# A change to a kernel

A Trainium2 kernel in Tile for eight cores. Each change is traced through the code before it is run; then its result is given, and at the end why.

## The inputs

From the reference program:

~~~python
D_MODEL = 1024
BATCH = 1
SEQ = 512
DEPTH = 1
CHUNK = 64
MIX_WIDTH = D_MODEL
ATTN_WIDTH = MIX_WIDTH // 2
ATTN_HEAD_DIM = 64
ATTN_HEADS = ATTN_WIDTH // ATTN_HEAD_DIM
ATTN_KV_HEADS = max(1, ATTN_HEADS // 4)
ATTN_GROUP = ATTN_HEADS // ATTN_KV_HEADS
WINDOW = 128
WIN_CHUNKS = WINDOW // CHUNK
DN_WIDTH = MIX_WIDTH - ATTN_WIDTH
DN_HEAD_DIM = 128
DN_HEADS = DN_WIDTH // DN_HEAD_DIM
DN_CONV_WIDTH = 4
N_EXPERTS = 32
TOP_K = 4
D_FF = D_MODEL
SWIGLU_LIMIT = 7.0
SWIGLU_ALPHA = 1.702
MOE_BLOCK = 128
NORM_EPS = 1e-6
IN_SIZES = (ATTN_HEADS * ATTN_HEAD_DIM, ATTN_KV_HEADS * ATTN_HEAD_DIM, ATTN_KV_HEADS * ATTN_HEAD_DIM,
            DN_WIDTH, DN_WIDTH, DN_WIDTH, DN_WIDTH, DN_HEADS, DN_HEADS)
IN_WIDTH = sum(IN_SIZES)
IN_SPLITS = tuple(int(s) for s in np.cumsum(IN_SIZES)[:-1])
kernel_name = "hybrid_swa_sink_gdn_moe_block"
~~~

The reference program's inputs, by name, type and shape, before any split over the cores:

~~~text
x: bfloat16 [1, 512, 1024]
norm_mix_w: bfloat16 [1, 1024]
w_in: bfloat16 [1, 1024, 2824]
attn_q_norm_w: bfloat16 [1, 64]
attn_k_norm_w: bfloat16 [1, 64]
attn_sinks: bfloat16 [1, 8]
dn_conv_w: bfloat16 [1, 4, 1536]
dn_a_log: bfloat16 [1, 4]
dn_dt_bias: bfloat16 [1, 4]
dn_out_norm_w: bfloat16 [1, 128]
w_out: bfloat16 [1, 1024, 1024]
norm_ffn_w: bfloat16 [1, 1024]
router_w: bfloat16 [1, 1024, 32]
router_b: bfloat16 [1, 32]
expert_w_gate_up: bfloat16 [1, 32, 1024, 2048]
expert_b_gate_up: bfloat16 [1, 32, 2048]
expert_w_down: bfloat16 [1, 32, 1024, 1024]
expert_b_down: bfloat16 [1, 32, 1024]
~~~

## The kernel

This version passes the check below. Parts that the changes do not touch are left out, as marked.

~~~python
from concourse import mybir, bass
BF = mybir.dt.bfloat16
F = mybir.dt.float32
I32 = mybir.dt.int32
A = mybir.AluOpType
AF = mybir.ActivationFunctionType
X = mybir.AxisListType.X
E8 = ("core_a", "core_b", "hbm")
RG = [list(range(8))]
EPS = 1e-6
C = 128
def input_shard_spec():
    return {
        "expert_w_gate_up": (None, E8, None, None),
        "expert_w_down": (None, E8, None, None),
        "expert_b_gate_up": (None, E8, None),
    }
class Arena:
    def __init__(self, pool, limit):
        self.pool, self.limit, self.held, self.names = pool, limit, [], {}
    def __call__(self, name, shape, dtype, s, e):
        if name in self.names:
            return self.pool.tile(shape, dtype, name=name, tag=name, offset=self.names[name])
        n = 1
        for d in shape[1:]:
            n *= d
        size = -(-n * mybir.dt.size(dtype) // 32) * 32
        self.place(name, size, s, e)
        return self.pool.tile(shape, dtype, name=name, tag=name, offset=self.names[name])
    def place(self, name, size, s, e):
        off = 0
        for o, z, s2, e2 in sorted(self.held):
            if s2 <= e and s <= e2 and o < off + size and off < o + z:
                off = o + z
        assert off + size <= self.limit, (name, off, size, [(q, sum(h[1] for h in self.held if h[2] <= q <= h[3])) for q in range(s, e + 1)])
        self.held.append((off, size, s, e))
        self.names[name] = off
def kernel(tc, ins, outs):
    nc = tc.nc
    V, S, G, T, P = nc.vector, nc.scalar, nc.gpsimd, nc.tensor, nc.sync
# ... lines 41 to 44 left out
    E = mybir.EngineType
    SYNC = mybir.DependencyInfo(mybir.DependencyClass.Sync, mybir.DependencyReason.DATA)
    def merge(gens, until=None):
        while gens:
            for g in list(gens):
                try:
                    next(g)
                except StopIteration:
                    gens.remove(g)
                    if g is until:
                        return
    with tc.sbuf_pool(name="sb", bufs=1) as pool, tc.psum_pool(name="pp", bufs=8) as pp:
        al = Arena(pool, 207 * 1024)
        def ps(dt=F):
            return pp.tile([128, 512] if dt == F else [128, 1024], dt, name="ps", tag="ps")
        spans = {"w00": (0, 60), "w01": (0, 60), "w10": (0, 60), "w11": (0, 52), "w20": (0, 52),
                 "w21": (30, 52), "w02": (30, 60), "w12": (30, 60), "w22": (30, 60)}
        for nm, (s0, e0) in spans.items():
            al.place(nm, 16384, s0, e0)
        for nm, kb, s0 in (
            [("acc", 8, 40), ("S1", 4, 40), ("Sg", 4, 40)]
            + [("y%d_" % e, 2, 40) for e in range(4)]
            + [("sgt%d" % e, 1, 40) for e in range(4)]
            + [("xe0", 2, 40), ("xe1", 2, 40), ("act0", 2, 50), ("act1", 2, 50), ("act2", 2, 50), ("act3", 2, 50), ("ga0", 2, 50), ("ga1", 2, 50), ("eex", 2, 50), ("up", 2, 50)]
        ):
# ... lines 70 to 72 left out
        W = al("W", [128, 8, 648], BF, 0, 10)
# ... lines 74 to 93 left out
        S.dma_start(out=wmix[:], in_=ins["norm_mix_w"][0].rearrange("(p k) -> p k", k=8))
        hd = ap_ // 2
        hf = ap_ % 2
        S.dma_start(out=cw[:, 0:128], in_=cwv[:, bass.ds(hd * 128 + 512, 128)])
        S.dma_start(out=cw[:, 128:256], in_=cwv[:, bass.ds(hd * 128, 128)])
        S.dma_start(out=cw[:, 256:320], in_=cwv[:, bass.ds(hd * 128 + hf * 64 + 1024, 64)])
        S.dma_start(out=cw[:, 320:384], in_=cwv[:, bass.ds(hd * 128 + (1 - hf) * 64 + 1024, 64)])
# ... lines 101 to 106 left out
        P.dma_start(out=W[:, :, 392:520], in_=wv[:, :, bass.ds(hd * 128 + 768, 128)])
        P.dma_start(out=W[:, :, 520:584], in_=wv[:, :, bass.ds(hd * 128 + hf * 64 + 1792, 64)])
        P.dma_start(out=W[:, :, 584:648], in_=wv[:, :, bass.ds(hd * 128 + (1 - hf) * 64 + 1792, 64)])
        P.dma_start(out=W[:, :, 0:64], in_=wv[:, :, bass.ds(sp * 64, 64)])
        P.dma_start(out=W[:, :, 64:128], in_=wv[:, :, bass.ds((sp // 4) * 64 + 512, 64)])
        P.dma_start(out=W[:, :, 256:264], in_=wv[:, :, 2816:2824])
        P.dma_start(out=W[:, :, 128:192], in_=wv[:, :, bass.ds((sp // 4) * 64 + 640, 64)])
        P.dma_start(out=W[:, :, 192:256], in_=wv[:, :, bass.ds(hd * 128 + hf * 64 + 2304, 64)])
        P.dma_start(out=par[:, 0:1], in_=ins["dn_a_log"][0, bass.ds(hd, 1)].partition_broadcast(128))
        P.dma_start(out=par[:, 1:2], in_=ins["dn_dt_bias"][0, bass.ds(hd, 1)].partition_broadcast(128))
        P.dma_start(out=wqk2[:, 0:1], in_=ins["attn_q_norm_w"][0].unsqueeze(1))
        P.dma_start(out=wqk2[:, 1:2], in_=ins["attn_k_norm_w"][0].unsqueeze(1))
        P.dma_start(out=sinks[:], in_=ins["attn_sinks"][0, bass.ds(sp, 1)].partition_broadcast(128))
        P.dma_start(out=onw[:], in_=ins["dn_out_norm_w"][0, bass.ds(hf * 64, 64)].partition_broadcast(128))
        wov = ins["w_out"][0]
        P.dma_start(out=wo[0:64, :, :], in_=wov[0:512, :].rearrange("(r p) n -> p r n", p=64))
        P.dma_start(out=wo[64:128, :, :], in_=wov[512:1024, :].rearrange("(r p) n -> p r n", p=64))
        P.dma_start(out=wr[:], in_=ins["router_w"][0].rearrange("(p k) n -> p k n", k=8))
        P.dma_start(out=wffk[:], in_=ins["norm_ffn_w"][0].rearrange("(p k) -> p k", k=8))
        P.dma_start(out=wffn[:], in_=ins["norm_ffn_w"][0].partition_broadcast(64))
        P.dma_start(out=rb[:], in_=ins["router_b"][0].partition_broadcast(64))
        P.dma_start(out=xo[:], in_=x[0, bass.ds(sp * 64, 64), :])
        P.dma_start(out=bdn[:], in_=ins["expert_b_down"][0])
        P.dma_start(out=bcol[:], in_=ins["expert_b_gate_up"][0].rearrange("e (a p m) -> p (e a) m", a=2, m=8))
        wgu_d, wd_d = ins["expert_w_gate_up"], ins["expert_w_down"]
        wt = {}
        late = ((0, 2), (3, 0), (3, 1), (1, 2), (2, 2), (3, 2))
        def load_w(e, j, after=None):
            wt[e, j] = w = al(("w00", "w01", "w10")[j] if e == 3 else "w%d%d" % (e, j), [128, 8, 1024], BF, 0, 0)
            src = (
                wgu_d[0, e].rearrange("(p k) n -> p k n", k=8)[:, :, j * 1024 : (j + 1) * 1024]
                if j < 2
                else wd_d[0, e].rearrange("(p k) n -> p k n", k=8)
            )
            n = 8 if (e, j) in late else 4
            for q in range(0, 8, n):
                d = P.dma_start(out=w[:, q : q + n, :], in_=src[:, q : q + n, :])
                if after is not None:
                    tc.add_manual_dep(d.ins, after.ins.name, SYNC)
# ... lines 146 to 164 left out
        tk = al("tk", [128, 4, 2], BF, 0, 60)
        iota1 = al("iota1", [128, C], BF, 0, 60)
        V.memset(onesb[:], 1.0)
        V.memset(wz[:], 0.0)
        V.memset(epst[:], EPS)
        V.memset(neg[:], -1e30)
        G.affine_select(out=identb[:], in_=onesb[:], pattern=[[-1, 128]], compare_op=A.is_equal, fill=0.0, base=0, channel_multiplier=1)
        V.memset(onesf[:], 1.0)
        G.affine_select(out=identf[:], in_=onesf[:], pattern=[[-1, 128]], compare_op=A.is_equal, fill=0.0, base=0, channel_multiplier=1)
        G.affine_select(out=sel4[:], in_=onesb[0:4, :].unsqueeze(1).to_broadcast([4, 4, 128]),
                        pattern=[[-1, 4], [0, 128]], compare_op=A.is_equal, fill=0.0, base=0, channel_multiplier=1)
        pads = [al("pad%d" % g, [128, 516], BF, 0, 19) for g in range(3)]
        for g in range(3):
# ... lines 178 to 181 left out
        def late_consts():
            G.affine_select(out=trib[:], in_=onesb[:], pattern=[[1, 128]], compare_op=A.is_gt, fill=0.0, base=0, channel_multiplier=-1)
            for i, n in enumerate((2, 8, 32)):
                b3 = blk[:, i, :].rearrange("p (a b) -> p a b", b=n)
                o3 = onesb[:].rearrange("p (a b) -> p a b", b=n)
                G.affine_select(out=b3, in_=o3, pattern=[[-n, 128 // n], [0, n]], compare_op=A.is_ge, fill=0.0, base=0, channel_multiplier=1)
                G.affine_select(out=b3, in_=b3, pattern=[[n, 128 // n], [0, n]], compare_op=A.is_ge, fill=0.0, base=n - 1, channel_multiplier=-1)
            G.iota(iota_i[:], pattern=[[1, C]], base=1, channel_multiplier=0)
            G.tensor_copy(iota1[:], iota_i[:])
            G.memset(selt[:], 0.0)
            G.iota(tk_i[:, :, 0], pattern=[[0, 4]], base=0, channel_multiplier=4)
# ... lines 193 to 198 left out
        def rsq(o, i, n):
            p = o.shape[0]
            S.activation(o, i, AF.Ln, scale=1.0 / n, bias=epst[0:p, :])
            S.activation(o, o, AF.Exp, scale=-0.5)
        def warm(n):
            pw_ = ps()
            for _ in range(n):
                T.matmul(pw_[:], lhsT=onesb[:], rhs=wz[:], start=True, stop=True)
        def fl(ap):
            return ap.rearrange("p t c -> p (t c)")
        def bc(col4, n):
            return col4.unsqueeze(2).to_broadcast([col4.shape[0], 4, n])
        man = tc.manual_schedule(engines={E.PE, E.Activation, E.DVE, E.Pool})
        man.__enter__()
        vp = nc.vector.partition_id()
# ... lines 214 to 223 left out
        def wscale(eng, c0, c1):
            eng.tensor_tensor(Wp[:, :, c0:c1], W[:, :, c0:c1], wmix[:].unsqueeze(2).to_broadcast([128, 8, c1 - c0]), A.mult)
        pts = []
        for t in range(4):
            pt = ps(BF)
            pts.append(pt)
            for k in range(8):
                T.transpose(pt[:, 128 * k : 128 * (k + 1)], xk[:, t, k, :], identb[:])
        def evac(eng, t):
            eng(xT[:, :, 128 * t : 128 * (t + 1)], pts[t][:].rearrange("p (k f) -> p k f", k=8))
        def ssq(t):
            if t != 1:
                S.activation(junk[:], x_sb[:, t, :], AF.Square, accum_out=ss[:, t : t + 1])
            else:
                V.scalar_tensor_tensor(out=junk2[:], in0=x_sb[:, t, :], scalar=1.0, in1=x_sb[:, t, :], op0=A.mult, op1=A.mult, accum_out=ss[:, t : t + 1])
        ssq(0)
        evac(V.tensor_copy, 0)
        ssq(1)
        evac(S.copy, 1)
        ssq(2)
        evac(V.tensor_copy, 2)
# ... lines 245 to 253 left out
        def rowbc(dst, cols, mask=None):
            for t in range(4):
                d = dst[:, 128 * t : 128 * (t + 1)]
                T.matmul(d, lhsT=cols[:, t : t + 1].to_broadcast([128, 128]), rhs=identf[:], start=True, stop=mask is None)
                if mask is not None:
                    T.matmul(d, lhsT=identb[:], rhs=mask[:], start=False, stop=True)
        diag = al("diag", [128, 3, 4, 128], BF, 0, 19)
        pcs = []
        for j in range(4):
            pc = ps()
            pcs.append(pc)
            T.matmul(pc[:, 0:384], lhsT=sel4[:, j, :], rhs=cw[:], start=True, stop=True)
        for j in range(4):
# ... lines 267 to 270 left out
        def proj(g):
            c0 = 264 + 128 * g
            pg = ps()
            pgs.append(pg)
            for k in range(8):
                T.matmul(pg[:], lhsT=Wp[:, k, c0 : c0 + 128], rhs=xT[:, k, :], start=(k == 0), stop=(k == 7))
        def pad_(g):
            V.tensor_tensor(pads[g][:, 3:515], pgs[g][:], Rb[:], A.mult)
        def conv(g):
            pc = ps()
            for j in range(4):
                T.matmul(pc[:], lhsT=diag[:, g, j, :], rhs=pads[g][:, j : j + 512], start=(j == 0), stop=(j == 3))
            S.activation(fT[g][:], pc[:], AF.Silu)
# ... lines 284 to 291 left out
        def attn_norm(t):
            qk = tok[:, t, 0:128]
            sqa = al("sqa%d" % (t % 2), [128, 128], F, 10, 29)
            s2 = ssa[:, 2 * t : 2 * t + 2]
            V.tensor_tensor(sqa[:], qk, qk, A.mult)
            V.tensor_reduce(s2, sqa[:].rearrange("p (a d) -> p a d", a=2), axis=X, op=A.add)
            rsq(s2, s2, 64)
            V.tensor_tensor(qkn[:, t, :].rearrange("p (a d) -> p a d", a=2), qk.rearrange("p (a d) -> p a d", a=2), s2.unsqueeze(2).to_broadcast([128, 2, 64]), A.mult)
        def attn_tr(t):
            if t % 2 == 0:
                aps.append(ps())
            pq = aps[-1]
            c = 128 * (t % 2)
            T.transpose(pq[0:64, c : c + 128], qkn[:, t, 0:64], identf[:])
            T.transpose(pq[0:64, 256 + c : 384 + c], qkn[:, t, 64:128], identf[:])
            if t % 2:
                hl = slice(128 * (t - 1), 128 * (t + 1))
                V.tensor_scalar(aq[:, hl], pq[0:64, 0:256], wqk[:], None, A.mult)
                S.copy(ak[:, hl], pq[0:64, 256:512])
        def tokp(t):
            pt = ps()
            for k in range(8):
                lh = xT[:, k, 128 * t : 128 * (t + 1)]
                T.matmul(pt[:, 0:264], lhsT=lh, rhs=Wp[:, k, 0:264], start=(k == 0), stop=(k == 7), skip_group_check=True)
                if k < 7:
                    T.matmul(pt[:, 0:128], lhsT=lh, rhs=wlo[:, k, :], start=False, stop=False, skip_group_check=True)
                if k == 6:
                    lh7 = xT[:, 7, 128 * t : 128 * (t + 1)]
                    T.matmul(pt[:, 0:128], lhsT=lh7, rhs=wlo[:, 7, :], start=False, stop=False, skip_group_check=True)
            S.activation(tok[:, t, :], pt[:, 0:264], AF.Copy, scale=rs[:, t : t + 1])
        pr = ps()
        proj(0)
        rowbc(pr, rs)
        S.copy(Rb[:], pr[:])
        proj(1)
        pad_(0)
# ... lines 328 to 363 left out
        for t in range(4):
            tl = slice(128 * t, 128 * (t + 1))
            T.transpose(pk[:, tl], kT[:, tl], identb[:])
            T.transpose(pv[:, tl], vT[:, tl], identb[:])
# ... lines 368 to 386 left out
        def decay():
            for t in range(4):
                tl = slice(128 * t, 128 * (t + 1))
                T.matmul(pkk[:, tl], lhsT=kT[:, tl], rhs=kT[:, tl], start=True, stop=True)
                T.matmul(pqk[:, tl], lhsT=kT[:, tl], rhs=qT[:, tl], start=True, stop=True)
            y = al("y", [128, 2, 4], F, 10, 29)
            y1 = al("y1", [128, 2, 4], F, 10, 29)
            V.tensor_scalar(y[:, 0, :], tok[:, :, bass.ds(vh + 256, 1)].rearrange("p t o -> p (t o)"), -1.0, None, A.mult)
            V.tensor_scalar(y[:, 1, :], tok[:, :, bass.ds(vh + 260, 1)].rearrange("p t o -> p (t o)"), par3[:, 1:2], None, A.add)
            V.scalar_tensor_tensor(out=y1[:], in0=y[:], scalar=-1.0, in1=y[:], op0=A.mult, op1=A.min)
            S.activation(y1[:], y1[:], AF.Exp)
            S.activation(y1[:], y1[:], AF.Ln, bias=1.0)
            warm(3)
            yield
            warm(7)
            V.scalar_tensor_tensor(out=y1[:], in0=y[:], scalar=0.0, in1=y1[:], op0=A.max, op1=A.add)
            pG = ps()
            T.matmul(pG[:, 0:4], lhsT=trile[:], rhs=y1[:, 1, :], start=True, stop=True)
            T.matmul(pG[:, 4:8], lhsT=onesf[:], rhs=y1[:, 1, :], start=True, stop=True)
            tmp = al("tmp", [128, 3, 4], F, 10, 29)
            V.scalar_tensor_tensor(out=tmp[:, 0, :], in0=lnn[:, 0:4], scalar=-0.5, in1=y1[:, 0, :], op0=A.mult, op1=A.subtract)
            V.tensor_scalar(tmp[:, 1, :], lnn[:, 4:8], -0.5, -2.4260151319598084, A.mult, A.add)
            V.tensor_scalar(tmp[:, 2, :], lnn[:, 0:4], -0.5, None, A.mult)
            V.tensor_scalar(lnb, y1[:, 0, :], -1.0, None, A.mult)
            yield
            nA = par3[:, 2:3]
            warm(3)
            V.scalar_tensor_tensor(out=rowA, in0=pG[:, 0:4], scalar=nA, in1=tmp[:, 0, :], op0=A.mult, op1=A.add)
            V.scalar_tensor_tensor(out=colS, in0=pG[:, 0:4], scalar=par3[:, 0:1], in1=tmp[:, 2, :], op0=A.mult, op1=A.add)
            V.scalar_tensor_tensor(out=rowQ, in0=pG[:, 0:4], scalar=nA, in1=tmp[:, 1, :], op0=A.mult, op1=A.add)
            V.tensor_scalar(Gt, pG[:, 4:8], nA, None, A.mult)
            V.tensor_tensor(kend, colS, Gt, A.add)
            prA = ps()
            rowbc(prA, rowA, negS)
            warm(3)
            for t in range(4):
                tl = slice(128 * t, 128 * (t + 1))
                S.activation(dA[:, tl], prA[:, tl], AF.Exp, bias=colS[:, t : t + 1])
            yield
            S.activation(ecol[:], col[:, 0:5, :], AF.Exp)
            warm(2)
        def late_decay():
# ... lines 429 to 435 left out
            for t in range(4):
                tl = slice(128 * t, 128 * (t + 1))
                S.activation(dQ[:, tl], prQ[:, tl], AF.Exp, bias=colS[:, t : t + 1])
                if t == 1:
# ... lines 440 to 444 left out
        def newt(n):
            return al(n, [128, 2, 128], BF, 20, 29)
        def mm2(p, lh, rh, first=True, last=True):
            for i in range(2):
                T.matmul(p[:, 128 * i : 128 * (i + 1)], lhsT=lh[:, i, :], rhs=rh[:, i, :], start=first and (last or i == 0), stop=last, skip_group_check=True)
        def mmi(p, rh):
            T.matmul(p[:, 0:256], lhsT=identb[:], rhs=fl(rh), start=False, stop=False, skip_group_check=True)
        def solve(h):
            hl = slice(256 * h, 256 * h + 256)
            ts = slice(2 * h, 2 * h + 2)
            V.tensor_tensor(fl(Br[:, ts, :]), pkk[:, hl], dA[:, hl], A.mult)
            def msk(eng, dst, i):
                eng.tensor_tensor(dst, Br[:, ts, :], mB[:, i, :].unsqueeze(1).to_broadcast([128, 2, 128]), A.mult)
            msk(V, X0[:, ts, :], 0)
            V.tensor_tensor(X0[:, ts, :], X0[:, ts, :], identb[:].unsqueeze(1).to_broadcast([128, 2, 128]), A.add)
            msk(V, Bl[:, 0, ts, :], 1)
            msk(G, Bl[:, 1, ts, :], 2)
            msk(G, Bl[:, 2, ts, :], 3)
            py = ps(BF)
            xx = X0[:, 2 * h : 2 * h + 2, :]
            for i in range(2):
                T.transpose(py[:, 128 * i : 128 * (i + 1)], xx[:, i, :], identb[:])
            yy = newt("Y0%d" % h)
            S.copy(fl(yy[:]), py[:, 0:256])
            yy = yy[:]
            yield
            for lv in range(3):
# ... lines 472 to 475 left out
                mm2(p1, yy, bb)
                S.activation(fl(nt[:]), p2[:, 0:256], AF.Copy, scale=-1.0)
                V.tensor_copy(fl(n1[:]), p1[:, 0:256])
                yield
                qt, z = newt("qt%d" % h), newt("z%d" % h)
                pz, p3 = ps(), ps()
                mm2(pz, nt, xx, True, False)
                mmi(pz, xx)
                mm2(p3, n1, nt)
                V.tensor_copy(fl(z[:]), pz[:, 0:256])
                S.activation(fl(qt[:]), p3[:, 0:256], AF.Copy, scale=-1.0)
                if lv < 2:
                    p5 = ps()
                    mm2(p5, xx, nt, True, False)
                    mmi(p5, yy)
                yield
                xn = newt("xn%d%d" % (lv, h))
                mm2(pz, qt, z, False, True)
                V.tensor_copy(fl(xn[:]), pz[:, 0:256])
                if lv < 2:
                    yn = newt("yn%d%d" % (lv, h))
                    mm2(p5, z, qt, False, True)
                    S.copy(fl(yn[:]), p5[:, 0:256])
                    yy = yn[:]
                xx = xn[:]
# ... lines 501 to 504 left out
        def attention():
# ... lines 506 to 517 left out
            for t in range(4):
# ... lines 519 to 521 left out
                if t:
                    T.matmul(psc[0:64, b + 64 : b + 128], lhsT=aq[:, b : b + 64], rhs=ak[:, b - 64 : b], start=True, stop=True)
                else:
                    T.matmul(psc[0:64, 64:128], lhsT=onesf[0:1, 0:64], rhs=neg[:], start=True, stop=True)
            yield
            am = al("am", [128, 4, 4], F, 20, 29)
            mx, nm, sm, es = am[:, 0, :], am[:, 1, :], am[:, 2, :], am[:, 3, :]
            V.tensor_reduce(mx, psc[:].rearrange("p (t k) -> p t k", t=4), axis=X, op=A.max)
            V.tensor_scalar(mx, mx, 0.125, snk[:], A.mult, A.max)
            V.tensor_scalar(nm, mx, -1.0, None, A.mult)
            yield
            Pb = al("Pb", [128, 4, 128], BF, 20, 29)
            for t in range(4):
                S.activation(Pb[:, t, :], psc[:, 128 * t : 128 * (t + 1)], AF.Exp, scale=0.125, bias=nm[:, t : t + 1], accum_out=sm[:, t : t + 1])
                if t == 1:
                    yield
            S.activation(es, nm, AF.Exp, bias=snk[:])
            yield
            V.tensor_add(sm, sm, es)
# ... lines 541 to 544 left out
            PT = al("PT", [128, 4, 128], BF, 20, 29)
            S.copy(fl(PT[:]), pPT[:, 0:512])
            yield
            pO = ps()
# ... lines 549 to 555 left out
        def ogate():
# ... lines 557 to 559 left out
            z4 = tok[:, :, 192:256]
            G.tensor_scalar(ez[:], z4, -80.0, None, A.max)
            G.tensor_tensor(gz[:], z4, onw[:].unsqueeze(1).to_broadcast([128, 4, 64]), A.mult)
            yield
            yield
            S.activation(ez[:], ez[:], AF.Exp, scale=-1.0)
            yield
            S.activation(ez[:], ez[:], AF.Ln, bias=1.0)
            yield
            S.activation(ez[:], ez[:], AF.Exp, scale=-1.0)
            G.tensor_tensor(gz[:], gz[:], ez[:], A.mult)
        gd, ga_ = decay(), attention()
        live = [gd, ga_]
        merge(live, gd)
        live = [solve(0), solve(1), late_decay()] + live + [ogate()]
# ... lines 575 to 597 left out
        for t in range(1, 4):
            T.matmul(pw[:, 128 * t : 128 * (t + 1)], lhsT=kw[:, t, :], rhs=xts[t], start=True, stop=True)
        S.activation(fl(wnn[:]), pw[:, 128:512], AF.Copy, scale=-1.0)
        usb = al("usb", [128, 3, 128], F, 20, 29)
        S.copy(fl(usb[:]), pu[:, 128:512])
        snd = al("snd", [128, 8, 64], BF, 20, 29)
        sndv = snd[:].rearrange("p s f -> p (s f)")
        ptr = ps(BF)
        def finish(t0, t1):
            tt = slice(t0, t1)
            o = orr[:, tt]
            rsq(o, o, 128)
            V.tensor_tensor(gz[:, tt, :], osb[:, tt, 0:64], gz[:, tt, :], A.mult)
            V.tensor_tensor(cat[:, tt, 64:128], gz[:, tt, :], o.unsqueeze(2).to_broadcast([128, t1 - t0, 64]), A.mult)
        def flip(t0, t1):
            for t in range(t0, t1):
                T.transpose(ptr[:, 128 * t : 128 * (t + 1)], cat[:, t, :], identb[:])
            S.copy(sndv[:, 128 * t0 : 128 * t1], ptr[:, 128 * t0 : 128 * t1])
        for t in range(4):
            tl = slice(128 * t, 128 * (t + 1))
            po = ps()
            if t:
                pv_ = ps()
                T.matmul(pv_[:, 0:128], lhsT=wnn[:, t - 1, :], rhs=Sb[:], start=True, stop=True)
                T.matmul(po[:, 128:256], lhsT=qT[:, tl], rhs=Sb[:], start=True, stop=True)
                warm(1 if t < 3 else 3)
                vn = al("vn%d" % t, [128, 128], BF, 20, 29)
                V.tensor_tensor(vn[:], pv_[:, 0:128], usb[:, t - 1, :], A.add)
                qs = al("qs%d" % t, [128, 128], F, 20, 29)
                S.activation(qs[:], po[:, 128:256], AF.Copy, scale=eq[:, t : t + 1])
            if t < 3:
                pS = ps()
                T.matmul(pS[:, 0:128], lhsT=ke[:, t, :], rhs=vn[:], start=True, stop=True)
                Sbn = al("Sb%d" % t, [128, 128], BF, 20, 29)
                if t == 0:
                    V.tensor_copy(Sbn[:], pS[:, 0:128])
                else:
                    V.scalar_tensor_tensor(out=Sbn[:], in0=Sf[:], scalar=egl[:, t : t + 1], in1=pS[:, 0:128], op0=A.mult, op1=A.add)
                if t < 2:
                    Sfn = al("Sf%d" % t, [128, 128], F, 20, 29)
                    if t == 0:
                        S.copy(Sfn[:], pS[:, 0:128])
                    else:
                        V.scalar_tensor_tensor(out=Sfn[:], in0=Sf[:], scalar=egl[:, t : t + 1], in1=pS[:, 0:128], op0=A.mult, op1=A.add)
                    Sf = Sfn
            T.matmul(po[:, 0:128], lhsT=intra[:, t, :], rhs=vn[:], start=True, stop=True)
# ... lines 644 to 647 left out
            if t:
                V.tensor_tensor(osb[:, t, :], po[:, 0:128], qs[:], A.add)
            else:
                S.copy(osb[:, t, :], po[:, 0:128])
            S.activation(junkb[:, 128 * t : 128 * t + 128], osb[:, t, :], AF.Square, accum_out=orr[:, t : t + 1])
            if t < 3:
# ... lines 654 to 660 left out
        for k in range(8):
            T.matmul(pmT[k // 4][:, 64 * (k % 4) : 64 * (k % 4) + 64], lhsT=xov[:, k, :], rhs=identb[0:64, 0:64], start=(k % 4 == 0), stop=False, skip_group_check=True)
        warm(4)
        bcf = al("bcf", [128, 4, 2, 8], F, 30, 60)
        V.tensor_copy(bcf[:, :, 0, :], bcol[:].rearrange("p (e a) m -> p e a m", a=2)[:, :, 0, :])
        V.tensor_scalar(bcf[:, :, 1, :], bcol[:].rearrange("p (e a) m -> p e a m", a=2)[:, :, 1, :], 1.0, None, A.add)
        wrf = al("wrf", [128, 8, 32], F, 20, 39)
        V.tensor_tensor(wrf[:], wr[:], wffk[:].unsqueeze(2).to_broadcast([128, 8, 32]), A.mult)
# ... lines 669 to 681 left out
        def wout(k):
            g = k // 4
            for r in range(8):
                mm = T.matmul(pmT[g][:, 64 * (k % 4) : 64 * (k % 4) + 64], lhsT=wov_[:, r, k, :], rhs=rcv[:, r, :], start=False, stop=(r == 7), skip_group_check=True)
            if k % 4 == 3:
                V.tensor_copy(hT[:, 4 * g : 4 * g + 4, :].rearrange("p k f -> p (k f)"), pmT[g][:, 0:256])
                S.activation(sqT[:, 256 * g : 256 * g + 256], pmT[g][:, 0:256], AF.Square)
            return mm
        def sums(g):
            for k in range(4 * g, 4 * g + 4):
                T.matmul(plg[0:64, 0:32], lhsT=hT[:, k, :], rhs=wrf[:, k, :], start=(k == 0), stop=(k == 7))
            for k in range(4 * g, 4 * g + 4):
                T.matmul(prs[0:64, 0:1], lhsT=sqT[:, 64 * k : 64 * k + 64], rhs=onesb[:, 0:1], start=(k == 0), stop=(k == 7))
        def tokmaj(g):
            for k in range(4):
                T.transpose(pth[g][0:64, 128 * k : 128 * k + 128], hT[:, 4 * g + k, :], identf[:])
# ... lines 698 to 706 left out
        load_w(2, 1, after=first)
# ... lines 708 to 715 left out
        gg = pgt_
        S.activation(hw[:], pth[0][0:64, :], AF.Copy, scale=rs2[:])
        G.tensor_tensor(pay[0][:], hw[:], wfp[:, 0:512], A.mult)
        V.scalar_tensor_tensor(out=lg[:, 0:32], in0=plg[0:64, 0:32], scalar=rs2[:], in1=rb[:], op0=A.mult, op1=A.add)
        V.max(out=m8[:], in_=lg[:, 0:32])
        V.tensor_scalar(gt[:, 0:1], m8[:, 0:1], -1.0, None, A.mult)
        S.activation(eg[:], lg[:, 0:32], AF.Exp, bias=gt[:, 0:1])
        V.memset(m8[:, 4:8], -3e38)
        V.match_replace(out=mr[:], in_to_replace=m8[:], in_values=lg[:], imm_value=3e38)
        V.scalar_tensor_tensor(out=eg[:], in0=mr[:, 0:32], scalar=3e38, in1=eg[:], op0=A.is_equal, op1=A.mult, accum_out=gt[:, 1:2])
        V.reciprocal(gt[:, 1:2], gt[:, 1:2])
        V.tensor_scalar(pgt_[:], eg[:], gt[:, 1:2], None, A.mult)
        V.scalar_tensor_tensor(out=pay[1][:], in0=pth[1][0:64, :], scalar=rs2[:], in1=wfp[:, 512:1024], op0=A.mult, op1=A.mult)
        for dst, src, i in ((gat_[:], pgt_[:], 1), (hn[0][:], pay[0][:], 2), (hn[1][:], pay[1][:], 3)):
            inc = cc.remote_dma_broadcast_einops(
                dst, src.rearrange_multi_partition("(p t) f -> p t f", t=4), remote_sem=cc.sems[i], repeat="R p t f -> S (R p) t f"
            )
            cc.wait_inc(cc.sems[i], inc, acquire=[dst])
# ... lines 734 to 736 left out
        gT = al("gT", [32, 64], BF, 40, 45)
        S.copy(gT[:], pgt[0:32, 0:64])
        S.preload_act_table_set("sigmoid_and_others")
        warm(3)
        Gm = gat_[:, :, bass.ds(vp * 4, 4)]
        M = al("M", [128, 4, 4], BF, 40, 60)
        V.tensor_scalar(M[:], Gm, 0.0, None, A.is_gt)
        ppos = ps()
        pp3 = ppos[:, 0:16].rearrange("p (t e) -> p t e", t=4)
        for t in range(4):
            T.matmul(pp3, lhsT=trib[:], rhs=M[:, t, :].unsqueeze(1).to_broadcast([128, 4, 4]), start=(t == 0), stop=False, skip_group_check=True)
        for t in range(3):
            T.matmul(pp3[:, t + 1 : 4, :], lhsT=identb[:], rhs=M[:, t, :].unsqueeze(1).to_broadcast([128, 3 - t, 4]), start=False, stop=(t == 2), skip_group_check=True)
        pos = al("pos", [128, 4, 4], F, 40, 60)
        V.scalar_tensor_tensor(out=pos[:], in0=pp3, scalar=1.0, in1=M[:], op0=A.add, op1=A.mult)
        Gmf = al("Gmf", [128, 4, 4], F, 40, 60)
        V.tensor_copy(Gmf[:], Gm)
        warm(2)
        S1 = al("S1", [128, 4, 4, C], BF, 40, 60)
        Sg = al("Sg", [128, 4, 4, C], BF, 40, 60)
        def slots(e):
            for t in range(4):
                G.tensor_scalar(Sg[:, e, t, :], iota1[:], pos[:, t, e : e + 1], Gmf[:, t, e : e + 1], A.is_equal, A.mult)
        slots(0)
        for e in range(4):
            for t in range(4):
                V.tensor_scalar(S1[:, e, t, :], iota1[:], pos[:, t, e : e + 1], None, A.is_equal)
        acc = al("acc", [128, 4, 1024], BF, 40, 60)
        xes = [al("xe%d" % i, [128, 8, C], BF, 40, 60) for i in range(2)]
        acts = [al("act%d" % i, [128, 8, C], BF, 50, 60) for i in range(4)]
        SgT = [al("sgt%d" % e, [C, 4, 128], BF, 40, 60) for e in range(4)]
        Y = [al("y%d_" % e, [C, 1024], BF, 50, 60) for e in range(4)]
        gas = [al("ga%d" % j, [128, 4 * C], F, 50, 60) for j in range(2)]
        ex, up = al("eex", [128, 4 * C], F, 50, 60), al("up", [128, 4 * C], F, 50, 60)
        hn_d = nc.dram_tensor("hn_d", [512, 1024], BF)
        for i in range(2):
            P.dma_start(out=hn_d[:, 512 * i : 512 * i + 512].rearrange("(q t) f -> q t f", t=4), in_=hn[i][:])
        xg = Y
        idx = al("idx", [128, 4], I32, 40, 60)
        def flip_x(e, xe):
            px = ps(BF)
            v = xg[e][:].rearrange("c (k f) -> c k f", k=8)
            for k in range(8):
                T.transpose(px[:, 128 * k : 128 * (k + 1)], v[:, k, :], identb[:])
            n = 4 * C
            V.tensor_copy(xe[:, 0:4, :].rearrange("p k c -> p (k c)"), px[:, 0:n])
            S.copy(xe[:, 4:8, :].rearrange("p k c -> p (k c)"), px[:, n : 2 * n])
        def gather(e, xe, rows=lambda k, t: hn[k // 4][:, t, 128 * (k % 4) : 128 * (k % 4) + 128]):
            for hh in range(2):
                px = ps()
                for k in range(4):
                    for t in range(4):
                        mm = T.matmul(px[:, C * k : C * (k + 1)], lhsT=rows(4 * hh + k, t), rhs=S1[:, e, t, :], start=(t == 0), stop=(t == 3))
                (S.copy if hh else V.tensor_copy)(xe[:, 4 * hh : 4 * hh + 4, :].rearrange("p k c -> p (k c)"), px[:, 0 : 4 * C])
            return mm
        def gate_up(e, w, xe, act, between=lambda: None):
            wgv = w[0][:].rearrange("p k (f m) -> p k m f", m=8)
            wuv = w[1][:].rearrange("p k (f m) -> p k m f", m=8)
            for j in range(2):
                if j:
                    between()
                pgu = []
                for wv_ in (wgv, wuv):
                    pg = ps()
                    for m in range(4):
                        for k in range(8):
                            T.matmul(pg[:, C * m : C * (m + 1)], lhsT=wv_[:, k, 4 * j + m, :], rhs=xe[:, k, :], start=(k == 0), stop=(k == 7))
                    pgu.append(pg)
                ga = gas[j]
                for m in range(4):
                    cl = slice(C * m, C * m + C)
                    V.tensor_scalar(ga[:, cl], pgu[0][:, cl], bcf[:, e, 0, 4 * j + m : 4 * j + m + 1], 7.0, A.add, A.min)
                S.activation(ex[:], ga[:], AF.Sigmoid, scale=1.702)
                for m in range(4):
                    cl = slice(C * m, C * m + C)
                    V.tensor_scalar(up[:, cl], pgu[1][:, cl], bcf[:, e, 1, 4 * j + m : 4 * j + m + 1], -6.0, A.add, A.max)
                V.tensor_tensor(ga[:], ga[:], ex[:], A.mult)
                V.scalar_tensor_tensor(out=act[:, 4 * j : 4 * j + 4, :].rearrange("p m c -> p (m c)"), in0=up[:], scalar=8.0, in1=ga[:], op0=A.min, op1=A.mult)
        def flip_sg(e, sgt):
            pst = ps(BF)
            for t in range(4):
                T.transpose(pst[0:C, 128 * t : 128 * (t + 1)], Sg[:, e, t, :], identb[:])
            S.copy(sgt[:].rearrange("p t c -> p (t c)"), pst[0:C, 0:512])
        def down(wd, act, y):
            py = [ps(), ps()]
            for mh in range(2):
                for hh in range(2):
                    for m in range(4 * mh, 4 * mh + 4):
                        T.matmul(py[hh][0:C, :], lhsT=act[:, m, :], rhs=wd[:, m, 512 * hh : 512 * hh + 512], start=(m == 0), stop=(m == 7))
            for hh in range(2):
                c = 512 * hh
                S.copy(y[:, c : c + 256], py[hh][0:C, 0:256])
                V.tensor_copy(y[:, c + 256 : c + 512], py[hh][0:C, 256:512])
        def scatter(sgt, y):
            for hh in range(2):
                sl = slice(512 * hh, 512 * hh + 512)
                for t in range(4):
                    pz = ps()
                    T.matmul(pz[:], lhsT=sgt[:, t, :], rhs=y[:, sl], start=True, stop=True)
                    V.tensor_tensor(acc[:, t, sl], pz[:], acc[:, t, sl], A.add)
        g0 = gather(0, xes[0])
        pcn = ps()
        for t in range(4):
            T.matmul(pcn[0:1, 0:4], lhsT=onesb[:, 0:1], rhs=M[:, t, :], start=(t == 0), stop=(t == 3))
        cmax = al("cmax", [1, 1], F, 40, 60)
        more = al("more", [1, 1], I32, 40, 60)
        V.tensor_reduce(cmax[:], pcn[0:1, 0:4], axis=X, op=A.max)
        V.tensor_scalar(more[:], cmax[:], float(C), None, A.is_gt)
        pix = ps()
        for e in range(1, 4):
            for t in range(4):
                T.matmul(pix[:, 2 * e : 2 * e + 2], lhsT=S1[:, e, t, :], rhs=tk[:, t, :], start=(e == 1 and t == 0), stop=(e == 3 and t == 3), skip_group_check=True)
        pid = al("pid", [128, 8], F, 40, 60)
        V.tensor_copy(pid[:, 2:8], pix[:, 2:8])
        pi3 = pid[:].rearrange("p (e u) -> p e u", u=2)
        V.tensor_tensor(idx[:, 1:4], pi3[:, 1:4, 0], pi3[:, 1:4, 1], A.add)
        pbs = [ps(), ps()]
        for hh in range(2):
            T.matmul(pbs[hh][0:64, :], lhsT=gT[:], rhs=bdn[:, 512 * hh : 512 * hh + 512], start=True, stop=True)
        id16 = al("id16", [128, 16], F, 40, 45)
        V.tensor_reduce(id16[:], identb[:].rearrange("q (r p) -> q p r", p=16), axis=X, op=A.add)
        for t in range(4):
            V.tensor_copy(selt[:].rearrange("q t (p u) -> q t p u", u=4)[:, t, :, t], id16[:])
        for i in range(2):
            S.copy(hres[:].rearrange("p (f k) -> p k f", k=8)[:, 4 * i : 4 * i + 4, :], pth[i][0:64, :].rearrange("p (k f) -> p k f", k=4))
        for hh in range(2):
            sl = slice(512 * hh, 512 * hh + 512)
            V.tensor_tensor(hres[:, sl], pbs[hh][0:64, :], hres[:, sl], A.add)
        for e in range(1, 4):
            g1 = G.indirect_dma_start(xg[e][:], None, hn_d[:, :], bass.IndirectOffsetOnAxis(ap=idx[:, e : e + 1], axis=0))
            if e == 1:
                g0 = g1
        for e in range(1, 4):
            slots(e)
        G.memset(acc[:], 0.0)
        man.__exit__(None, None, None)
        load_w(0, 2, after=g0)
        def flips(e):
            if e < 3:
                flip_x(e + 1, xes[(e + 1) % 2])
            flip_sg(e, SgT[e])
        for e in range(3):
            gate_up(e, [wt[e, 0], wt[e, 1]], xes[e % 2], acts[e], lambda: flips(e))
            if e == 0:
                load_w(3, 0, after=g0)
                load_w(3, 1, after=g0)
                load_w(1, 2, after=g0)
                load_w(2, 2, after=g0)
            if e == 1:
                load_w(3, 2)
        man = tc.manual_schedule(engines={E.PE, E.Activation, E.DVE, E.Pool})
        man.__enter__()
        gate_up(3, [wt[3, 0], wt[3, 1]], xes[1], acts[3], lambda: flips(3))
        cols = [(0, 512), (512, 768), (768, 1024)]
        np_ = len(cols)
        part = [al("part%d" % i, [128, 4, h - l], BF, 53, 60) for i, (l, h) in enumerate(cols)]
        inb = [al("inb%d" % i, [128, 4, h - l], BF, 53, 60) for i, (l, h) in enumerate(cols)]
        fin = [al("fin%d" % i, [64, h - l], BF, 53, 60) for i, (l, h) in enumerate(cols)]
        gat = [al("gat%d" % i, [64, 8, h - l], BF, 53, 60) for i, (l, h) in enumerate(cols)]
        def dn(q, e):
            l, h = cols[q]
            py = ps()
            for m in range(8):
                T.matmul(py[0:C, 0 : h - l], lhsT=acts[e][:, m, :], rhs=wt[e, 2][:, m, l:h], start=(m == 0), stop=(m == 7))
            mid = (h - l) // 2
            S.copy(Y[e][:, l : l + mid], py[0:C, 0:mid])
            V.tensor_copy(Y[e][:, l + mid : h], py[0:C, mid : h - l])
        _, (m_,) = nc.values_load_multi_w_load_instructions(
            more[:], engines=[E.PE, E.Activation, E.DVE, E.SP, E.Pool], min_val=0, max_val=1, skip_runtime_bounds_check_because="a comparison's 0 or 1"
        )
        over = {E.PE: m_, E.Activation: m_, E.DVE: m_, E.SP: m_}
        dn(0, 0)
        with tc.If(m_ == 1, preferred_fallthrough_block=False) as cmp:
            if True:
                osg = S1[0:C, 1, :, :]
                oact = S1[:, 2:4, :, :].rearrange("p a t c -> p (a t) c") if C == 128 else acts[0][:]
                hnx = al("w00", [128, 8, 1024], BF, 0, 0)
                P.dma_start(out=hnx[:, 0:4, :], in_=hn_d[:, :].rearrange("(q t) f -> q t f", t=4))
                for p in range(1, 512 // C):
                    for o in range(4):
                        ws = []
                        for j, nm in enumerate(("w11", "w20", "w21")):
                            w = al(nm, [128, 8, 1024], BF, 0, 0)
                            ws.append(w)
                            src = (
                                wgu_d[0, o].rearrange("(p k) n -> p k n", k=8)[:, :, j * 1024 : (j + 1) * 1024]
                                if j < 2
                                else wd_d[0, o].rearrange("(p k) n -> p k n", k=8)
                            )
                            P.dma_start(out=w[:], in_=src)
                        for t in range(4):
                            V.tensor_scalar(S1[:, 0, t, :], iota1[:], float(C * p), pos[:, t, o : o + 1], A.add, A.is_equal)
                            V.tensor_scalar(Sg[:, 0, t, :], S1[:, 0, t, :], Gmf[:, t, o : o + 1], None, A.mult)
                        gather(0, xes[0], lambda k, t: hnx[:, t, 128 * k : 128 * k + 128])
                        gate_up(o, ws, xes[0], oact)
                        flip_sg(0, osg)
                        down(ws[2], oact, Y[1])
                        scatter(osg, Y[1])
        dn(0, 1)
        def scat(q):
            l, h = cols[q]
            for t in range(4):
                pz = ps()
                for e in range(4):
                    T.matmul(pz[:, 0 : h - l], lhsT=SgT[e][:, t, :], rhs=Y[e][:, l:h], start=(e == 0), stop=(e == 3))
                V.tensor_tensor(part[q][:, t, :], pz[:, 0 : h - l], acc[:, t, l:h], A.add)
        col_ = tc.collective(replica_groups=RG, shared_outs=[u[:] for u in inb + gat], sems=2 * np_)
        cc = col_.__enter__()
        def send(q):
            inc = cc.remote_dma_broadcast_einops(inb[q][:], part[q][:], remote_sem=cc.sems[q], rearrange="R (S p) t n -> S (R p) t n")
            cc.wait_inc(cc.sems[q], inc, acquire=[inb[q][:]])
        def owner(q):
            l, h = cols[q]
            pz = ps()
            for t in range(4):
                T.matmul(pz[0:64, 0 : h - l], lhsT=selt[:, t, :], rhs=inb[q][:, t, :], start=(t == 0), stop=(t == 3))
            V.tensor_tensor(fin[q][:], pz[0:64, 0 : h - l], hres[:, l:h], A.add)
            inc = cc.remote_dma_broadcast_einops(gat[q][:], fin[q][:], remote_sem=cc.sems[np_ + q], repeat="R p f -> S p R f")
            cc.wait_inc(cc.sems[np_ + q], inc, acquire=[gat[q][:]])
            P.dma_start(out=out[0].rearrange("(r p) d -> p r d", p=64)[:, :, l:h], in_=gat[q][:])
        for q, e in ((0, 2), (1, 0), (0, 3), (1, 1)):
            dn(q, e)
        scat(0)
        send(0)
        for q, e in ((1, 2), (1, 3), (2, 0)):
            dn(q, e)
        owner(0)
        scat(1)
        send(1)
        for e in range(1, 4):
            dn(2, e)
        owner(1)
        scat(2)
        send(2)
        owner(2)
        col_.__exit__(None, None, None)
        man.__exit__(None, None, None)
~~~

## The check

Each version is built for the chip and then run in the instruction-level simulator with its race detector on. The run must end, and the outputs must be finite and agree with the reference within bounds. A version can fail by a data race, a semaphore race, a deadlock, NaN or inf, wrong values, a read of memory that it has not written, or a refusal by the build. The simulator fills memory that was never written with NaN and refuses most reads of bytes that still belong to an earlier tile. Tile gives a tile its slot at its first write; tiles of one tag take their slots in the order in which the code first writes them, while other ready work may be reordered; a deadlock over slots is found when the kernel is built.

## Change 1, to the kernel above

~~~diff
--- before.py
+++ after.py
@@ -817,16 +817,6 @@
             for t in range(4):
                 T.transpose(pst[0:C, 128 * t : 128 * (t + 1)], Sg[:, e, t, :], identb[:])
             S.copy(sgt[:].rearrange("p t c -> p (t c)"), pst[0:C, 0:512])
-        def down(wd, act, y):
-            py = [ps(), ps()]
-            for mh in range(2):
-                for hh in range(2):
-                    for m in range(4 * mh, 4 * mh + 4):
-                        T.matmul(py[hh][0:C, :], lhsT=act[:, m, :], rhs=wd[:, m, 512 * hh : 512 * hh + 512], start=(m == 0), stop=(m == 7))
-            for hh in range(2):
-                c = 512 * hh
-                S.copy(y[:, c : c + 256], py[hh][0:C, 0:256])
-                V.tensor_copy(y[:, c + 256 : c + 512], py[hh][0:C, 256:512])
         def scatter(sgt, y):
             for hh in range(2):
                 sl = slice(512 * hh, 512 * hh + 512)
@@ -904,33 +894,57 @@
         _, (m_,) = nc.values_load_multi_w_load_instructions(
             more[:], engines=[E.PE, E.Activation, E.DVE, E.SP, E.Pool], min_val=0, max_val=1, skip_runtime_bounds_check_because="a comparison's 0 or 1"
         )
-        over = {E.PE: m_, E.Activation: m_, E.DVE: m_, E.SP: m_}
         dn(0, 0)
-        with tc.If(m_ == 1, preferred_fallthrough_block=False) as cmp:
-            if True:
-                osg = S1[0:C, 1, :, :]
-                oact = S1[:, 2:4, :, :].rearrange("p a t c -> p (a t) c") if C == 128 else acts[0][:]
-                hnx = al("w00", [128, 8, 1024], BF, 0, 0)
-                P.dma_start(out=hnx[:, 0:4, :], in_=hn_d[:, :].rearrange("(q t) f -> q t f", t=4))
-                for p in range(1, 512 // C):
-                    for o in range(4):
-                        ws = []
-                        for j, nm in enumerate(("w11", "w20", "w21")):
-                            w = al(nm, [128, 8, 1024], BF, 0, 0)
-                            ws.append(w)
-                            src = (
-                                wgu_d[0, o].rearrange("(p k) n -> p k n", k=8)[:, :, j * 1024 : (j + 1) * 1024]
-                                if j < 2
-                                else wd_d[0, o].rearrange("(p k) n -> p k n", k=8)
-                            )
-                            P.dma_start(out=w[:], in_=src)
-                        for t in range(4):
-                            V.tensor_scalar(S1[:, 0, t, :], iota1[:], float(C * p), pos[:, t, o : o + 1], A.add, A.is_equal)
-                            V.tensor_scalar(Sg[:, 0, t, :], S1[:, 0, t, :], Gmf[:, t, o : o + 1], None, A.mult)
-                        gather(0, xes[0], lambda k, t: hnx[:, t, 128 * k : 128 * k + 128])
-                        gate_up(o, ws, xes[0], oact)
-                        flip_sg(0, osg)
-                        down(ws[2], oact, Y[1])
+        with tc.If(m_ == 1, preferred_fallthrough_block=False):
+            osg = S1[0:C, 1, :, :]
+            oact = S1[:, 2:4, :, :].rearrange("p a t c -> p (a t) c")
+            hnx, wg, wu, wdn = (al(nm, [128, 8, 1024], BF, 0, 0) for nm in ("w00", "w11", "w20", "w21"))
+            bq = al("bq", [128, 4], BF, 40, 60)
+            bqf = al("bqf", [128, 4], F, 40, 60)
+            guv = wgu_d[0].rearrange("e (p k) (a q n) -> e q a p k n", k=8, a=2, q=4)
+            dnv = wd_d[0].rearrange("e (q p c) n -> e q p c n", q=4, c=2)
+            bv = ins["expert_b_gate_up"][0].rearrange("e (a q p c) -> e q a p c", a=2, q=4, c=2)
+            P.dma_start(out=hnx[:, 0:4, :], in_=hn_d[:, :].rearrange("(q t) f -> q t f", t=4))
+            with tc.For_i(1, 512 // C, 1):
+                V.tensor_scalar(pos[:], pos[:], -float(C), None, A.add)
+                with tc.For_i(0, 4, 1) as o:
+                    for t in range(4):
+                        V.tensor_scalar(S1[:, 0, t, :], iota1[:], pos[:, t, bass.ds(o, 1)], None, A.is_equal)
+                        V.tensor_scalar(Sg[:, 0, t, :], S1[:, 0, t, :], Gmf[:, t, bass.ds(o, 1)], None, A.mult)
+                    gather(0, xes[0], lambda k, t: hnx[:, t, 128 * k : 128 * k + 128])
+                    flip_sg(0, osg)
+                    with tc.For_i(0, 4, 1) as q:
+                        for a_, w in ((0, wg), (1, wu)):
+                            P.dma_start(out=w[:, :, 0:256], in_=guv[bass.ds(o, 1), bass.ds(q, 1), a_].rearrange("e q p k n -> (e q p) k n"))
+                            P.dma_start(out=bq[:, 2 * a_ : 2 * a_ + 2], in_=bv[bass.ds(o, 1), bass.ds(q, 1), a_].rearrange("e q p c -> (e q p) c"))
+                        P.dma_start(out=wdn[:, 0:2, :], in_=dnv[bass.ds(o, 1), bass.ds(q, 1)].rearrange("e q p c n -> (e q p) c n"))
+                        V.tensor_copy(bqf[:, 0:2], bq[:, 0:2])
+                        V.tensor_scalar(bqf[:, 2:4], bq[:, 2:4], 1.0, None, A.add)
+                        pg = ps()
+                        for a_, w in ((0, wg), (1, wu)):
+                            for c in range(2):
+                                for k in range(8):
+                                    T.matmul(
+                                        pg[:, C * (2 * a_ + c) : C * (2 * a_ + c + 1)],
+                                        lhsT=w[:, k, c:256:2],
+                                        rhs=xes[0][:, k, :],
+                                        start=(k == 0),
+                                        stop=(k == 7),
+                                    )
+                        ga = gas[0]
+                        for c in range(2):
+                            cl, cu = slice(C * c, C * c + C), slice(C * c + 2 * C, C * c + 3 * C)
+                            V.tensor_scalar(ga[:, cl], pg[:, cl], bqf[:, c : c + 1], 7.0, A.add, A.min)
+                            V.tensor_scalar(up[:, cl], pg[:, cu], bqf[:, 2 + c : 3 + c], -6.0, A.add, A.max)
+                        h2 = slice(0, 2 * C)
+                        S.activation(ex[:, h2], ga[:, h2], AF.Sigmoid, scale=1.702)
+                        V.tensor_tensor(ga[:, h2], ga[:, h2], ex[:, h2], A.mult)
+                        V.scalar_tensor_tensor(out=oact[:, 0:2, :].rearrange("p m c -> p (m c)"), in0=up[:, h2], scalar=8.0, in1=ga[:, h2], op0=A.min, op1=A.mult)
+                        py = [ps(), ps()]
+                        for hh in range(2):
+                            for c in range(2):
+                                T.matmul(py[hh][0:C, :], lhsT=oact[:, c, :], rhs=wdn[:, c, 512 * hh : 512 * hh + 512], start=(c == 0), stop=(c == 1))
+                            S.copy(Y[1][:, 512 * hh : 512 * hh + 512], py[hh][0:C, :])
                         scatter(osg, Y[1])
         dn(0, 1)
         def scat(q):
~~~

### Trace

**1. Hunks, in order.**
- First hunk: `down` is removed (two PSUM tiles, writes of `Y`).
- Second hunk, head: `over` and `as cmp` go; `m_` and `dn(0, 0)` stay.
- Second hunk, tiles: `hnx, wg, wu, wdn` on names `w00, w11, w20, w21`; new names `bq` and `bqf`; `oact` loses its `C` test.
- Second hunk, views: `guv`, `dnv`, `bv` over the local expert weights and bias.
- Second hunk, loops: `For_i(1, 4)`, `For_i(0, 4) as o`, `For_i(0, 4) as q` replace Python loops. `pos` is shifted in place, and one quarter of the hidden width is handled per `q`.
- PSUM tag `ps`: per `o`, three tiles from `gather` and `flip_sg`. Per `q`, `pg`, two `py` and eight `pz`.

**2. Are removed names still used?** `down` was called only as `down(ws[2], oact, Y[1])`, which also goes. `over` has no reader in the printed tail, which is complete from `gate_up` on, and `cmp` had no `Else`. Nothing dangles.

**3. Do the four weight tiles overwrite weights still needed?** `load_w` names expert 3's tiles `("w00", "w01", "w10")[j]`. So `hnx` replaces `wt[3, 0]`, last read in `gate_up(3, ...)`, which is traced before the branch. `w11` is `wt[1, 1]`, while `w20` and `w21` are `wt[2, 0]` and `wt[2, 1]`, all read by `gate_up(1)` and `gate_up(2)`. The later `dn` calls read `w02`, `w12`, `w22` and `w10`, and none of these is touched. `part`, `inb`, `fin` and `gat` may share bytes with `w11`, `w20` and `w21` (life 53 to 60 against at most 52), but they are first written after the branch.

**4. Space for the new names.** `bq` is 4 × 2 = 8 bytes, rounded to 32. `bqf` is 16 bytes, rounded to 32. The growth is 64 bytes per partition. The arena total cannot be formed, since lines with other allocations are left out, and growth this small does not call for a sum.

**5. Does the quarter split keep the column and row mapping?** Before, hidden column 8f+m sat at partition f, chunk m, and the down rows `(p k)` with k=8 matched.
- `guv` splits 2048 columns as a=2, q=4, n=256. `w[:, k, c:256:2]` picks columns 2f+c for f = 0..127, which is 128 stationary columns.
- `dnv` splits 1024 rows as q=4, p=128, c=2, so the row is 256q+2p+c.
- `bv` splits 2048 as (2, 4, 128, 2), so the bias element is 256q+2p+c within half a.

At q=0, f=5, c=1 all three name hidden unit 11. At q=3, f=127, c=1 all name 1023. The maps agree, and the contraction row 8p+k of `guv` matches `gather`, whose chunk k is still produced from `hnx` as before.

**6. Bias and clamp.** `bq[:, 0:2]` and `bq[:, 2:4]` are both loaded before `bqf` is formed. The up half adds 1.0, then `A.add, A.max` with -6.0, then `min` 8.0, as `bcf` and `gate_up` do. `pg` column blocks are C·(2a+c): gate at 0 and 128, up at 256 and 384. `cu` is C·c+2C, which gives 256 and 384. These agree.

**7. PSUM accumulation in `pg`.** Four groups share one bank. Could a later `start=(k == 0)` damage an earlier group? The Trainium skill's PSUM page says `first_mm` clears bits and not data over the zone. Each group ends at k=7 before the next starts, so finished sums stay. `py` runs c=0 with start and c=1 with stop, 512 fp32 columns, one bank each.

**8. Slot matching with the shifted `pos`.** Trip 1 turns pos 129..256 into 1..128, trip 2 does so for 257..384, trip 3 for 385..512. An unselected token has pos 0, which becomes -128, -256, -384 and never equals `iota1` in 1..128. This equals the former `iota1 + C*p == pos`. After the branch nobody reads `pos`, so the in-place change harms nothing.

**9. Reads before writes inside the loops.** `S1[:, 0]` and `Sg[:, 0]` are written before `gather` and `flip_sg`. `osg` occupies `S1[0:C, 1]`, and `oact` occupies `S1[:, 2:4]`, of which only chunks 0 and 1 are written and read. `ex` and `up` are used on columns 0 to 255 only, each written first. `wdn` is loaded for chunks 0 and 1, the two read. `Y[1]` is written in full before `scatter`. `hnx[:, 0:4]` is loaded once and t runs to 3. No unwritten byte is read.

**10. Accumulation over q.** `scatter(osg, Y[1])` runs four times per `o` and adds into `acc`, which `G.memset(acc[:], 0.0)` cleared. Since the down product is linear over hidden units, the four additions sum to the old one, with three more bf16 roundings. That is small.

**11. PSUM slots and order across back edges.** The q body uses 11 `ps` tiles over 8 slots. Each is read by one evacuation soon after its matmuls, and no tile stays open while eight others are taken, so no cycle appears. The next trip's DMAs into `w`, `bq` and `wdn` meet the previous trip's reads; Tile tracks these accesses, and its default back edge is a drain and all-engine barriers. Does `dn(0, 1)` collide with `Y[1]`? It is traced after the branch, so the same tracking orders it.

**12. Operand legality.** The stationary step of 2 elements lies in the range the skill gives for fast weight load, and a stepped SBUF read is allowed. DVE reads `pg` and `pz` as its only PSUM tensor, and all SBUF inputs start at partition 0. The `rearrange("e q p k n -> (e q p) k n")` merges two size-1 dims; `rearrange("p t o -> p (t o)")` on `tok` already merges a size-1 dim after a register slice. `pos[:, t, bass.ds(o, 1)]` is a pointer scalar at a register offset. It is a `[P, 1]` operand, which the engine takes, but the printed code has no precedent with a register in it, and the skill does not say. The DMAs from SP do not cast, provided the bias is bf16; that declaration of `bcol` is left out.

**13. Is the branch run?** `more` is set where an expert has more than 128 of 512 tokens. The average is 512·4/32 = 64, so the body is probably skipped in the run, and then its build is what counts. The mapping holds if it is taken.

**14. Weighing.** No certain fault was found. The riskiest new access is `pos[:, t, bass.ds(o, 1)]` as a scalar, together with loops nested in the branch under manual scheduling; a refusal by the build is the leading alternative. The riskiest data change, the quarter layout, is closed by `dnv` with `"e (q p c) n -> e q p c n"` matching `c:256:2`. The forecast is a pass.

Verdict before the run: it passes the check (chance of passing: 73 in 100).

### Result

The version passed the check.

## Why change 1 passed

A near version deadlocked:

~~~text
concourse.bass_interp.DeadlockException: Deadlock detected!
Tile w21_2060 (needed by I-2155, InstDMACopy from kernel.py::920) is waiting for a slot of tag 'w21' (without tag= or offset=, a tile's tag is its name) of pool 'sb' (bufs=1); live tiles on the bytes of that tag's free slots: bq_2061.
If tiles on the same bytes must be live at the same time, give one of them other bytes, for example with offset= or a larger ring window.
Core 0, ins I-2156, InstTensorCopy from kernel.py::921 deadlocked waiting for instruction I-2155, InstDMACopy from kernel.py::920 to start in instruction I-2156
[cut]
~~~

From that version to this one:

~~~diff
--- before.py
+++ after.py
@@ -900,6 +900,6 @@
             oact = S1[:, 2:4, :, :].rearrange("p a t c -> p (a t) c")
             hnx, wg, wu, wdn = (al(nm, [128, 8, 1024], BF, 0, 0) for nm in ("w00", "w11", "w20", "w21"))
-            bq = al("bq", [128, 4], BF, 53, 60)
-            bqf = al("bqf", [128, 4], F, 53, 60)
+            bq = al("bq", [128, 4], BF, 40, 60)
+            bqf = al("bqf", [128, 4], F, 40, 60)
             guv = wgu_d[0].rearrange("e (p k) (a q n) -> e q a p k n", k=8, a=2, q=4)
             dnv = wd_d[0].rearrange("e (q p c) n -> e q p c n", q=4, c=2)
~~~

The place most likely to break is the bytes of the two new tiles. The arena places by declared life: `place` moves a name past a held range only when `s2 <= e and s <= e2`. Three of the four weight names reused in the branch were placed earlier with lives that end at 52, such as `"w21": (30, 52)`, but the branch writes them again after those lives have ended; only `w00` lives to 60. The call `al(nm, [128, 8, 1024], BF, 0, 0)` finds the name in `self.names` and does not place it anew.

In the near version `bq` had life 53 to 60. That does not meet 30 to 52, so `place` could give it bytes inside `w21`, and it did: the message names `bq_2061` as live on the bytes of the slot that `w21_2060` needs. `wdn` is `w21`; its load, I-2155, comes after the first `bq` write and before the bias copy. Counted from the diff's line 900, line 920 is that load and line 921 is `V.tensor_copy(bqf[:, 0:2], bq[:, 0:2])`, which is I-2156. So the load waited for the bytes of `bq`, while a reader of `bq` waited for the load to start.

With life 40 to 60, `bq` and `bqf` meet the lives of `w11`, `w20` and `w21`, and of `w00` (0 to 60), so `place` moves them clear of all four. This rule comes from the code and the message. The branch as taken at run time: not run, as far as the printed result shows.

On a chip. No chip run of this version is shown, and a pass in the simulator leaves that open.

The trace in hindsight. The outcome was right, but the trace did not reach the place that decides it. Step 4 checked only size: it noted "The growth is 64 bytes per partition" (32 + 32, correct) and left out where those bytes lie against weights rewritten after their declared life. Step 3 saw the needed fact for `part`, `inb`, `fin` and `gat` ("life 53 to 60 against at most 52") but did not apply it to `bq` and `bqf`.

Two details are false, and neither decides the outcome. Step 10's "three more bf16 roundings" undercounts: `Y[1]` and `acc` are both bf16, and each is now rounded four times per `o` instead of once, so there are three more roundings of each. Step 11's "read by one evacuation" does not hold for `pg`, which four `tensor_scalar` calls read. Step 11's "no cycle appears" concerned `ps` slots and holds. Step 13's "probably skipped" is a guess from an average of 64. The pass settles the doubts of steps 12 and 14 on whether the build takes the register-offset scalar and the nested loops; it does not settle the arithmetic of the branch if that was skipped.

To carry over. When a change adds an arena tile used beside names that are rewritten after their declared life, compare the new tile's life with the life given at each old name's `place` call, since only overlapping lives are kept on separate bytes.
